# A change to a kernel

A Trainium2 kernel in raw Bass. Each change is traced through the code before it is run; then its result is given, and at the end why.

## The inputs

From the reference program:

~~~python
D_MODEL = 1024
BATCH = 1
SEQ = 512
DEPTH = 1
HEAD_DIM = 64
ATTN_SCALE = HEAD_DIM ** -0.5
SWA_Q_HEADS = 8
SWA_KV_HEADS = 2
SWA_GROUP = SWA_Q_HEADS // SWA_KV_HEADS
SWA_WINDOW = 128
SWA_BLOCK = 128
MOBA_HEADS = 8
MOBA_BLOCK = 256
MOBA_TOPK = 3
MOBA_Q_CHUNK = 32
NUM_BUCKETS = 32
MAX_EXACT = NUM_BUCKETS // 2
MAX_DISTANCE = 2048
N_ATTN_HEADS = SWA_Q_HEADS + MOBA_HEADS
SWA_Q_W = SWA_Q_HEADS * HEAD_DIM
SWA_KV_W = SWA_KV_HEADS * HEAD_DIM
MOBA_W = MOBA_HEADS * HEAD_DIM
N_BRANCHES = 2
IN_WIDTHS = (SWA_Q_W, SWA_KV_W, SWA_KV_W, MOBA_W, MOBA_W, MOBA_W, D_MODEL, D_MODEL)
IN_TOTAL = SWA_Q_W + 2 * SWA_KV_W + 3 * MOBA_W + N_BRANCHES * D_MODEL
D_FF = 4 * D_MODEL
N_MOD = 6
RMS_EPS = 1e-6
DEPTH_2 = 2
CHUNK = 64
N_A = DEPTH_2 // 2
N_B = DEPTH_2 - N_A
CONV_WIDTH = 3
N_HEADS = 16
HEAD_DIM_2 = D_MODEL // N_HEADS
D_FF_2 = -(-8 * D_MODEL // (3 * 256)) * 256
Q_BLOCK = 128
LN_EPS = 1e-5
DEEPNORM_ALPHA = (2.0 * DEPTH_2) ** 0.25
def setup_inputs(seed=0):
    out = dict(first_inputs(seed))
    for name, value in second_inputs(seed + 1).items():
        if name != "x":
            out[name + "_2"] = value
    return out
def setup_inputs(seed=0):
    import zlib
    import numpy as np
    out = dict(_drawn_inputs(seed))
    spreads = {}
    factors = {'norm1_g': 8.0,
     'norm2_g': 3.367,
     'attn_sinks': 64.0,
     'final_g': 2.922,
     'b_ada_2': 4.093,
     'w_ada_kv_2': 2.913,
     'b_ada_kv_2': 8.0,
     'w_k_2': 5.517,
     'w_f_2': 8.0,
     'b_f_2': 8.0,
     'attn_w_q_2': 5.52}
    for name, (base, spread) in spreads.items():
        noise = np.random.default_rng([zlib.crc32(name.encode()), seed]).standard_normal(out[name].shape)
        drawn = base * np.exp(spread * noise) if base else spread * noise
        out[name] = __import__('jax').numpy.asarray(drawn.astype(out[name].dtype))
    for name, factor in factors.items():
        out[name] = (out[name] * factor).astype(out[name].dtype)
    return out
~~~

## The kernel

This version passes the check below. Parts that the changes do not touch are left out, as marked.

~~~python
import math
from contextlib import ExitStack
import numpy as np
import concourse.bass as bass
from concourse import mybir
F = mybir.dt.float32
R = mybir.dt.float32r
ALU = mybir.AluOpType
ACT = mybir.ActivationFunctionType
P = 128
T = 512
D = 1024
KT = D // P
# ... lines 14 to 18 left out
QSCALE = 0.125
NW = 2
# ... lines 21 to 27 left out
for _name, _w in VECS:
# ... lines 29 to 36 stand in the diff
    n = np.maximum(dist, 0)
    nf = np.maximum(n, 1).astype(np.float32)
    large = 16 + (np.log(nf / np.float32(16)) / np.float32(math.log(128.0)) * np.float32(16)).astype(np.int32)
    return np.where(n < 16, n, np.minimum(large, 31))
def constants():
    c = np.zeros((P, NC), np.float32)
    i = np.arange(P)
    c[i, C_ID + i] = 1.0
# ... lines 45 to 51 stand in the diff
        hot[int(buckets(np.array(dist))) if ok else 32, col] = 1.0
    return c, hot
QA_BANKS = [(6, 7), (0, 4)]
class Signal:
    def __init__(self, sem):
        self.sem, self.n, self.at = sem, 0, {}
    def up(self, *event, by=1):
        self.n += by
        return self.also(*event, by=by)
    def also(self, *event, by=1):
        assert self.at.setdefault(event, self.n) == self.n, event
        return by
# ... lines 64 to 66 left out
    def wait_ge(self, signal, *event):
        if self.counting:
            return
        value = signal.at[event]
        if value > self.met.get(signal.sem.name, 0):
            self.met[signal.sem.name] = value
            self.eng.wait_ge(signal.sem, value)
# ... lines 74 to 80 left out
SLOTS = []
# ... lines 82 to 143 left out
    kind, slot = job
# ... lines 145 to 175 left out
        for _ in range(n):
# ... lines 177 to 186 left out
            steps.append(("score", tiled[0] // 4, tiled[0] % 4))
# ... lines 188 to 198 left out
    for n, kind in enumerate(kinds):
# ... lines 200 to 202 left out
        for at, step in enumerate(seq):
# ... lines 204 to 215 left out
    for _ in units:
# ... lines 217 to 220 left out
STEPS1 = attention_steps(["swa"] * 8 + ["causal"] * 8, JOBS1, [8] * 16, 4)
JOBS2 = [(f"f{w}{g}", AT_FOX + 2 * g + (w == "v")) for g in (1, 2, 3) for w in "kv"] + [("o", AT_O)]
STEPS2 = attention_steps(["causal"] * 16, JOBS2, [8] * 12 + [3] * 4, AT_FOX + 3)
# ... lines 224 to 259 left out
def build(nc, a, out_t, scratch):
    with ExitStack() as ctx:
        names = [0]
        def sb(stack, shape, dt):
            names[0] += 1
            return stack.enter_context(nc.sbuf_tensor(f"t{names[0]}", [P] + shape, dt))
        banks = ctx.enter_context(nc.psum_tensor("ps", [P, 8 * T], F))
        psum = [banks[:, T * i:T * (i + 1)] for i in range(8)]
        x_t = sb(ctx, [KT, T], F)
        raw = sb(ctx, [NRAW, 2048], F)
        WH = sb(ctx, [NW, 2048], R)
        WL = sb(ctx, [NW, 2048], R)
        H_t = sb(ctx, [2, KT, T], R)
# ... lines 273 to 279 stand in the diff
        wfr = sb(ctx, [P], F)
# ... lines 281 to 284 left out
        with ExitStack() as ph:
            ada_mem["start"] = [sb(ph, [2048], F)[:, :] for _ in range(8)]
            norm_mem["n1"] = norm_memory(ph)
            tb33 = sb(ph, [16], F)
# ... lines 289 to 296 stand in the diff
                pt1 = sb(ph, [2, 1280], R)
# ... lines 298 to 316 left out
        with ExitStack() as ph:
            room = sb(ph, [2 * KT * T], F)
            ada_mem["ffn"] = [room[:, 2048 * i:2048 * (i + 1)] for i in range(3)]
            KVf = sb(ph, [12288], R)
            norm_mem["n5"] = norm_memory(ph)
# ... lines 322 to 335 stand in the diff
            norm_mem["n7"] = norm_memory(ph)
            AC7 = [sb(ph, [2, 4, T], R) for _ in range(2)]
# ... lines 338 to 343 left out
            return t[:, 0, :, :], t[:, 1, :, :]
# ... lines 345 to 350 stand in the diff
        X = [x_t[:, k, :] for k in range(KT)]
        HH = halves(H_t)
        hq = halves(KVt[:, 0:8192].rearrange("p (s k n) -> p s k n", s=2, k=KT))
        xf = x_t[:, :, :].rearrange("p k n -> p (k n)")
        cs_first = banks[:, T:3 * T]
        blocks = [slice(i * P, (i + 1) * P) for i in range(4)]
        skew, table = scratch["skew"], scratch["table"]
        x_keep = scratch["x"][:, :].rearrange("(kt p) n -> p kt n", p=P)
        sp_b = [xf[:, 0:1280], xf[:, 1280:2560]]
# ... lines 360 to 376 stand in the diff
            return vec[:, VCOL[name] + 8 * l:VCOL[name] + 8 * l + 8]
        def mcol(v, k):
            return mods[:, v * 8 + k:v * 8 + k + 1]
        def slot_view(t, n):
            kt, w = SHAPE[SLOTS[n][0]]
            return t[:, n % NW, :].rearrange("p (kt n) -> p kt n", kt=kt)
# ... lines 383 to 407 stand in the diff
        def bias_of(st, h, q):
# ... lines 409 to 426 left out
        mm, = signals("matmul_group_done")
# ... lines 428 to 432 left out
        cst_in, vec_in, sink_in, bf_in, tab_in, hot_in, wf_in = signals(
# ... lines 434 to 438 left out
        w_hi, w_lo_d, w_lo_p = signals("weight_hi weight_lo_by_dve weight_lo_by_pool")
        a_evac, a_hi, a_norm, a_exp, a_gate = signals("act_evacuated act_hi_half act_norm_step act_probabilities act_forget")
        d_cols, d_ada, d_lo, d_evac, x_res, d_norm, d_soft, d_fox = signals(
            "dve_columns dve_ada_sum dve_lo_half dve_evacuated residual_added dve_norm_step dve_softmax_step dve_forget")
        p_lo, p_sum, p_ew, p_x, p_zero, p_fox = signals(
            "pool_lo_half pool_norm_sum pool_elementwise pool_x_scaled pool_zeroed pool_forget")
# ... lines 445 to 461 left out
        def program_pe(pe, on):
# ... lines 463 to 471 left out
            def mm3(o, wh, wl, xh, xl, first, last):
                pe.matmul(o, wh, xh, start=first, stop=False)
                pe.matmul(o, wh, xl, start=False, stop=False)
                return pe.matmul(o, wl, xh, start=False, stop=last)
# ... lines 476 to 485 left out
                    def tile(i, kt, begin, end):
                        xh, xl, ready = src(kt)
                        for signal, event in ready:
                            on.wait_ge(signal, *event)
                        if kt == 0:
                            claim(4 * bset + i)
                        c = blocks[i]
                        return mm3(psum[4 * bset + i][:, :], hi[:, kt % 4, c], lo[:, kt % 4, c], xh, xl, begin, end)
# ... lines 494 to 514 left out
                            ins.then_inc(mm.sem, mm.up("slot", n))
# ... lines 516 to 546 left out
            def score(st, h, i, bank):
                hd = heads[st][h]
                k0, _, N = score_span(hd, i)
                tok, kr = blocks[i], slice(k0, k0 + N)
# ... lines 551 to 571 stand in the diff
                claim(bank)
                for n, (i, col) in enumerate(group_blocks(hd["kind"], g)):
# ... lines 574 to 580 left out
            def weighted(st, h, j):
                hd = heads[st][h]
                kind, bank = hd["kind"], 4 + h % 2
# ... lines 584 to 594 left out
                pe.matmul(o, vl, ph, start=False, stop=j == 3, skip_group_check=True).then_inc(mm.sem, mm.up("sum", st, h, j))
# ... lines 596 to 607 left out
            def job_unit(name, n, i, u, bank, site):
                hi, lo = slot_view(WH, n), slot_view(WL, n)
# ... lines 610 to 612 left out
                if name[-2:-1] == "v" and name != "kva":
                    half, tok = u // 4, blocks[2 * i + u // 4]
# ... lines 615 to 627 left out
            def o_unit(n, k, kt, bank):
                if kt == 0:
                    slot_lo(on, n)
                    claim(bank)
# ... lines 632 to 639 stand in the diff
                if kts[-1] == 7:
# ... lines 641 to 691 left out
            on.wait_ge(a_evac, "vt")
            for j in range(4):
                ins = pe.transpose(psum[2][:, blocks[j]], vt_b[:, blocks[j]], ident)
            ins.then_inc(mm.sem, mm.up("vt"))
            freed[2] = [(d_lo, ("va", 0))]
# ... lines 697 to 705 stand in the diff
                gemm_a("w_branch_a", 0, 512 * hf, 1, of_a, 1, ("ya", hf), lambda i, hf=hf: [(d_evac, ("ya", hf, i))])
                gemm_a("w_in", 0, 3328 + 512 * hf, 2, of_h("h1"), 0, ("gb", hf), lambda i, hf=hf: [(a_evac, ("gb", hf, i))])
# ... lines 708 to 710 left out
                gemm_a("w_out", 0, 512 * hf, 2, of_tile(MG, "mg"), hf, ("wo", hf),
                       lambda i, hf=hf: [(x_res, ("wo", 4 * hf + i))], "i" if hf else "k")
# ... lines 713 to 733 left out
                gemm_a("conv_w_out_2", 0, 512 * hf, 2, of_tile(YC, "yc"), hf, ("co", hf),
                       lambda i, hf=hf: [(x_res, ("co", 4 * hf + i))])
# ... lines 736 to 784 left out
            def forget():
                claim(0)
# ... lines 787 to 793 stand in the diff
            for hf in range(2):
                gemm_a("attn_w_q_2", 0, 512 * hf, 2, lambda k: (hq[0][:, k, :], hq[1][:, k, :], [(d_lo, ("hq", k))]), hf,
# ... lines 796 to 820 left out
        def kv_free(on, name):
            if name in ("k0", "v0"):
                on.wait_ge(mm, "sum", 1, 7, 3)
            elif name in ("fk0", "fv0"):
# ... lines 825 to 848 stand in the diff
            return psum[bank][:, 0:n], pts[st][:, 0, b0:b0 + n], pts[st][:, 1, b0:b0 + n]
        def turned_free(on, st, h, g):
            if h:
                last = {"causal": g, "swa": 2 * g + 1}[heads[st][h - 1]["kind"]]
                if last < 4:
                    on.wait_ge(mm, "sum", st, h - 1, last)
        def prob(st, h, i):
            hd = heads[st][h]
            n, off = score_span(hd, i)[1], OFF[hd["kind"]][i]
# ... lines 858 to 865 stand in the diff
        H_FREE = {"h2": "end of h1", "h3": "end of h2", "h4": "end of h3", "h5": "end of h4"}
# ... lines 867 to 872 left out
        def program_act(act, on):
# ... lines 874 to 878 left out
                act.activation(WH[:, n % NW, :], raw[:, n % NRAW, :], ACT.Copy).then_inc(w_hi.sem, w_hi.up("slot", n))
# ... lines 880 to 884 left out
                act.activation(WH[:, n % NW, s], raw[:, n % NRAW, s], ACT.Copy).then_inc(w_hi.sem, w_hi.up("slot", n, c))
# ... lines 886 to 912 left out
            def modulate(site, name, k, src, A, B, fold, dst):
                bufs, order = norm_buffers(site), HALVES[site]
# ... lines 915 to 925 left out
                act.activation(dst[0][:, k, :], b, ACT.Copy).then_inc(a_hi.sem, a_hi.up(name, k))
# ... lines 927 to 929 left out
            def normed(site, name, A, B, fold, src=None):
                for k in range(KT):
                    modulate(site, name, k, src[k % 2] if src else X[k], A, B, fold, HALVES_OF.get(name, HH))
                    if name != "h5":
# ... lines 934 to 945 stand in the diff
                elif name[0] == "g":
                    k = 2 * int(name[1]) + i
                    on.wait_ge(mm, "job", n, i)
                    act.activation(sg_b[k], psum[bank][:, :], ACT.Copy).then_inc(a_evac.sem, a_evac.up("gate", k))
# ... lines 950 to 952 left out
                else:
                    kv_free(on, name)
                    on.wait_ge(mm, "job", n, i)
                    src, hi, lo = places_of_values(name, bank, i)
# ... lines 957 to 964 left out
                    act.activation(es, neg, ACT.Exp, bias=heads[st][h]["sink"]).then_inc(a_exp.sem, a_exp.up("sink", st, h))
            def attention(st, tiles_done, turns_done):
                tile, turn = tiles_done, turns_done
                for step in stage_steps[st]:
# ... lines 969 to 979 left out
                    elif what == "norm":
# ... lines 981 to 983 left out
                        act.activation(prob(st, h, 3), prob(st, h, 3), ACT.Copy, scale=stats(h)[4][:, 3:4]).then_inc(
                            a_exp.sem, a_exp.up("scaled", st, h, 3))
                    elif what == "t":
                        h, g = step[1:]
                        src, hi, lo = weights_turned(st, h, g, 2 + turn % 2)
# ... lines 989 to 991 left out
                        act.activation(hi, src, ACT.Copy).then_inc(a_hi.sem, a_hi.up("pt", st, h, g))
# ... lines 993 to 1001 stand in the diff
            for i, bank in enumerate((0, 4)):
                on.wait_ge(mm, "row", i)
                act.activation(rrow[0:16, T * i:T * (i + 1)], psum[bank][0:16, :], ACT.Copy).then_inc(
# ... lines 1005 to 1031 left out
            act.activation(vt_b, psum[7][:, :], ACT.Copy).then_inc(a_evac.sem, a_evac.up("vt"))
# ... lines 1033 to 1118 left out
            def ffn2(l, site, AC, spare, g_b, f_b):
# ... lines 1120 to 1134 left out
                for f in range(5):
# ... lines 1136 to 1153 left out
                    if f == 4:
                        for k in range(4, 8):
# ... lines 1156 to 1162 stand in the diff
            at_end("act", 5, a_hi)
# ... lines 1164 to 1166 left out
            for t in range(4):
                queries("q2", t, t, "q2", 0, t)
            take(1)
# ... lines 1170 to 1176 stand in the diff
            act.activation(e1, e1, ACT.Exp, scale=-1.0).then_inc(a_gate.sem, a_gate.up("exp"))
# ... lines 1178 to 1181 left out
            take(1)
# ... lines 1183 to 1199 stand in the diff
            attention(2, 4, 0)
# ... lines 1201 to 1222 left out
        def program_dve(dve, on):
# ... lines 1224 to 1227 left out
                    w_lo_d.sem, w_lo_d.up("slot", n))
# ... lines 1229 to 1239 left out
                ins.then_inc(d_ada.sem, d_ada.up("sum", j))
# ... lines 1241 to 1267 left out
                    d_cols.sem, d_cols.up("scale", name))
# ... lines 1269 to 1312 left out
            def normed(site, name, layer=False, tm=None, x_before=None):
                on.wait_ge(mm, site, "rs")
                for k in range(KT):
# ... lines 1316 to 1322 left out
                    if layer:
                        dve.tensor_tensor(X[k], X[k], psum[7][:, :], ALU.subtract).then_inc(
                            d_norm.sem, d_norm.up(site, "centred", k))
                        on.wait_ge(d_norm, site, "centred", k)
                    dve.tensor_tensor(dst, X[k], psum[5][:, :], ALU.mult).then_inc(
# ... lines 1328 to 1332 left out
            def low_half(lo, src, hi, *event):
# ... lines 1334 to 1346 stand in the diff
                elif name[0] == "g":
# ... lines 1348 to 1350 left out
                else:
                    src, hi, lo = places_of_values(name, bank, i)
                    low_half(lo, src, hi, name, i)
            def score(st, h, i, bank):
                hd = heads[st][h]
# ... lines 1356 to 1369 left out
                dve.tensor_scalar(neg[:, i:i + 1], mx[:, i:i + 1], hd["sink"] if hd["sink"] is not None else LOW, -1.0,
                                  ALU.max, ALU.mult).then_inc(d_soft.sem, d_soft.up("neg", st, h, i))
# ... lines 1372 to 1383 left out
            def attention(st, tiles_done, turns_done):
                tile, turn, scored = tiles_done, turns_done, 0
                for step in stage_steps[st]:
# ... lines 1387 to 1398 left out
                    elif what == "t":
                        h, g = step[1:]
                        src, hi, lo = weights_turned(st, h, g, 2 + turn % 2)
                        turn += 1
                        low_half(lo, src, hi, "pt", st, h, g)
# ... lines 1404 to 1411 stand in the diff
# ... lines 1412 to 1583 left out
                            d_evac.sem, d_evac.up("up", l, n, i))
# ... lines 1585 to 1620 left out
            def fox_cols():
# ... lines 1622 to 1624 left out
                fold("hq", cA, cB, V1, V1 + 1, g2, b2, 96)
# ... lines 1626 to 1632 stand in the diff
            normed("n5", "hq", True, x_before=last_dn(0, "n5"))
# ... lines 1634 to 1640 left out
            on.wait_ge(a_gate, "exp")
            dve.tensor_scalar(z2, e1, 2.0, None, ALU.add).then_inc(d_fox.sem, d_fox.up("plus"))
            on.wait_ge(d_fox, "plus")
            dve.reciprocal(z2, z2).then_inc(d_fox.sem, d_fox.up("recip"))
            take(1)
            for t in range(4, 8):
# ... lines 1647 to 1655 stand in the diff
            on.wait_ge(p_fox, "gate")
            dve.scalar_tensor_tensor(out=z1, in0=z1, scalar=0.0, in1=z3, op0=ALU.min, op1=ALU.subtract).then_inc(
                d_fox.sem, d_fox.up("log"))
            on.wait_ge(d_fox, "log")
# ... lines 1660 to 1670 stand in the diff
            scaled_cols("n6", cC, cD, vec8("ln1_g_2", 1), vec8("ln1_b_2", 1), p_x, "n5", 7)
# ... lines 1672 to 1690 left out
            at_end("dve", 7, d_lo)
# ... lines 1692 to 1700 stand in the diff
                if c == 3:
# ... lines 1702 to 1716 left out
                    signal.sem, signal.up("landed", j, by=16))
# ... lines 1718 to 1734 left out
            def start(st, h):
                if st == 1:
                    hd = heads[1][h]
# ... lines 1738 to 1741 left out
                    src = bass.AP(tensor=skew.tensor, offset=hd["table"] * SKEW + P - 1, ap=[[pitch, P], [1, hd["width"]]])
                    signal = bias_in[h % 2]
                    pool.dma_start(bias_b[h % 2][:, 0:hd["width"]], src).then_inc(signal.sem, signal.up("landed", h, by=16))
                    return
# ... lines 1746 to 1762 stand in the diff
                    if what == "take":
                        slot[0] += 1
                    elif what == "piece":
                        piece(step[1], step[2])
# ... lines 1767 to 1776 stand in the diff
                on.wait_ge(a_hi, "h1", k)
                pool.tensor_tensor(HH[1][:, k, :], norm_buffers("n1")[k % 2], HH[0][:, k, :].bitcast(F), ALU.subtract).then_inc(
# ... lines 1779 to 1794 left out
                ins.then_inc(p_zero.sem, p_zero.up("zero", 1, i))
# ... lines 1796 to 1801 left out
                wf_in.sem, wf_in.up("landed", by=16))
# ... lines 1803 to 1843 left out
            take(2)
# ... lines 1845 to 1855 stand in the diff
            pool.tensor_tensor(z2, e1, e1, ALU.mult).then_inc(p_fox.sem, p_fox.up("w2"))
            on.wait_ge(p_fox, "w2")
            pool.tensor_scalar(z3, z2, 2.0 / 17, 2.0 / 15, ALU.mult, ALU.add).then_inc(p_fox.sem, p_fox.up("term", 15))
            for n in range(13, 0, -2):
                on.wait_ge(p_fox, "term", n + 2)
                pool.tensor_tensor(z3, z3, z2, ALU.mult).then_inc(p_fox.sem, p_fox.up("times", n))
                on.wait_ge(p_fox, "times", n)
                pool.tensor_scalar(z3, z3, 2.0 / n, 1.0, ALU.add, ALU.mult).then_inc(p_fox.sem, p_fox.up("term", n))
            on.wait_ge(p_fox, "term", 1)
            pool.tensor_tensor(z3, z3, e1, ALU.mult).then_inc(p_fox.sem, p_fox.up("gate"))
            pool.memset(z2, 1.0).then_inc(p_fox.sem, p_fox.up("one"))
            on.wait_ge(p_fox, "gate")
# ... lines 1868 to 1877 stand in the diff
            at_end("pool", 6, p_fox)
# ... lines 1879 to 1887 left out
        def program_sp(sp, on):
            slot = [0]
            def load(n):
                kind, w, r0, c0 = SLOTS[n]
# ... lines 1892 to 1897 left out
                    signal.sem, signal.up("landed", n, by=16))
# ... lines 1899 to 1909 left out
                    signal.sem, signal.up("landed", j, by=16))
# ... lines 1911 to 1925 left out
                    x_in[hf].sem, x_in[hf].up("landed", by=16))
# ... lines 1927 to 1949 left out
                    x_in[2 + hf].sem, x_in[2 + hf].up("landed", by=16))
# ... lines 1951 to 1964 left out
            sp.dma_start(x_t[:, :, :], x_keep).then_inc(keep_in.sem, keep_in.up("landed", by=16))
# ... lines 1966 to 1983 left out
        def _(eng):
            program_pe(eng, Waits(eng, False))
        @block.scalar
        def _(eng):
            program_act(eng, Waits(eng, False))
        @block.vector
        def _(eng):
            program_dve(eng, Waits(eng, False))
        @block.gpsimd
        def _(eng):
            program_pool(eng, Waits(eng, False))
def kernel(**inputs):
# ... lines 1996 to 2000 left out
    arrays = {}
# ... lines 2002 to 2007 left out
    arrays["adakv_t"] = np.ascontiguousarray(g["w_ada_kv_2"].T)
# ... lines 2009 to 2021 stand in the diff
# ... lines 2022 to 2031 left out
    scratch = {"table": nc.dram_tensor("bias_rows", (16, ROW), F, kind="Internal").ap(),
               "skew": nc.dram_tensor("skew", (16, SKEW), F, kind="Internal").ap(),
# ... lines 2034 to 2037 left out
~~~

## The check

Each version is built for the chip and then run in the instruction-level simulator with its race detector on. The run must end, and the outputs must be finite and agree with the reference within bounds. A version can fail by a data race, a semaphore race, a deadlock, NaN or inf, wrong values, a read of memory that it has not written, or a refusal by the build. The simulator fills memory that was never written with NaN and refuses most reads of bytes that still belong to an earlier tile. The race detector takes semaphore waits and drains, with what follows from them, as order. Queue order serves between TensorE's matmuls and transposes, except in the row-tile case below; on another engine it does not order a compute instruction's write after an earlier compute instruction's read, whatever the distance. It also counts as data races, when nothing orders them, two engines on one PSUM bank and 32-partition quadrant, reads included; two matmuls from different row tiles of one tiling mode into one bank and quadrant; and two Pool instructions in which different Q7 cores both read or both write the same 16 partitions, the cores being counted from each operand's start partition. A wait on an engine's compute instruction covers its earlier compute instructions. Most reads of SBUF or PSUM bytes last written under another tensor's name are refused, padding included.

## Change 1, to the kernel above

~~~diff
--- before.py
+++ after.py
@@ -29,8 +29,8 @@
     VCOL[_name] = _n
     _n += _w
 NV = _n
-C_ID, C_ONE, C_MASK, C_HEAD = 0, 128, 256, 768
-NC = 784
+C_ID, C_ONE, C_MASK, C_HEAD, C_LOW = 0, 128, 256, 768, 784
+NC = 786
 SKEW = P * 648
 ROW = 1024
 def buckets(dist):
@@ -45,7 +45,8 @@
     c[:, C_ONE:C_ONE + P] = 1.0 / D
     j = np.arange(T)
     c[:, C_MASK:C_MASK + T] = np.where(384 + i[:, None] - j[None, :] >= 0, 0.0, NEG)
-    c[:, C_HEAD:C_HEAD + 16] = (i[:, None] % 32 == np.arange(16)[None, :])
+    c[:, C_HEAD:C_HEAD + 16] = (i[:, None] % 16 == np.arange(16)[None, :])
+    c[0:16, C_LOW], c[16:32, C_LOW + 1] = 1.0, 1.0
     hot = np.zeros((33, 1024), np.float32)
     for col, dist, ok in [(m, 511 - m, 511 - m >= 0) for m in range(640)] + \
                          [(640 + m, 255 - m, 0 <= 255 - m < 128) for m in range(384)]:
@@ -273,7 +274,7 @@
         csb = [sb(ctx, [D], F) for _ in range(2)]
         vec = sb(ctx, [NV], F)
         mods = sb(ctx, [160], F)
-        cst = sb(ctx, [2 * P + 16], F)
+        cst = sb(ctx, [2 * P + 18], F)
         cols = sb(ctx, [64], F)
         stat = sb(ctx, [2, 5, 4], F)
         small = sb(ctx, [32], F)
@@ -289,8 +290,8 @@
             hot = sb(ph, [1024], F)
             rrow = sb(ph, [1024], F)
         with ExitStack() as outer:
-            Qa = sb(outer, [2, 4, T], R)
-            Qb = sb(outer, [2, 4, T], R)
+            Qa = sb(outer, [8, T], R)
+            Qb = sb(outer, [8, T], R)
             sg_b = [sb(outer, [T], F)[:, :] for _ in range(4)]
             with ExitStack() as ph:
                 KV1 = [sb(ph, [6144], R) for _ in range(2)]
@@ -322,14 +323,13 @@
             g5_b = [sb(ph, [T], F)[:, :] for _ in range(4)]
             AC5 = [KVf[:, 4096 * i:4096 * (i + 1)].rearrange("p (s k n) -> p s k n", s=2, k=4) for i in range(2)]
             f5_b = norm_mem["n5"]["sq"]
-            wfh, wfl = KVf[:, 8192:8320], KVf[:, 8320:8448]
+            wfh, wfl = KVf[:, 8192:8448], KVf[:, 8448:8704]
         with ExitStack() as ph:
-            Q2 = sb(ph, [2, KT, T], R)
+            Q2 = sb(ph, [16, T], R)
             with ExitStack() as inner:
                 KVt = sb(inner, [12288], R)
                 pt2 = sb(inner, [2, 1280], R)
-                AFr = [sb(inner, [T], R) for _ in range(2)]
-                BF = sb(inner, [T], R)
+                QF = [sb(inner, [T], R) for _ in range(2)]
             with ExitStack() as top:
                 norm_mem["n6"] = norm_memory(top)
         with ExitStack() as ph:
@@ -345,6 +345,7 @@
         ident = cst[:, C_ID:C_ID + P]
         ones = cst[:, C_ONE:C_ONE + P]
         hmask = cst[:, 2 * P:2 * P + 16]
+        upper, lower = cst[0:32, 2 * P + 16:2 * P + 17], cst[0:32, 2 * P + 17:2 * P + 18]
         rmse, lne = cols[:, 1:2], cols[:, 2:3]
         cA, cB, cC, cD, cE, cF = (cols[:, 8 + 8 * i:16 + 8 * i] for i in range(6))
         col4 = cols[:, 56:64]
@@ -360,17 +361,20 @@
         bias_b = [xf[:, 2560:3072], xf[:, 3072:3584]]
         vt_b = X[7]
         AF = xf[:, 2560:3072]
-        z1, z2, z3 = (xf[0:16, 512 * i:512 * (i + 1)] for i in range(3))
-        fr = xf[0:16, 3072:3584]
-        e1 = xf[0:16, 3584:4096]
+        z1, z2, z3 = (xf[0:32, 512 * i:512 * (i + 1)] for i in range(3))
+        fr = xf[0:32, 3072:3584]
+        e1 = xf[0:32, 3584:4096]
         maskT = xf[:, 3584:4096]
-        fF = xf[0:16, 1536:2048]
-        fhi = KVt[:, 8448:8960]
+        fF = xf[0:32, 1536:2048]
+        fhi = KVt[:, 8704:9216]
         KV2 = [KVt[:, 6144 * i:6144 * (i + 1)] for i in range(2)]
         def k_view(b):
             return b[:, 0:4096].rearrange("p (s h n) -> p s h n", s=2, h=4)
         def v_view(b):
             return b[:, 4096:6144].rearrange("p (s t n) -> p s t n", s=2, t=4)
+        def forget_cols(t):
+            return t.rearrange("p (k a n) -> p k a n", k=KT, a=2)
+        gate_cols = wfr[:, :].rearrange("p (k a n) -> p k a n", k=KT, a=1).broadcast_to([P, KT, 2, 16])
         def mod8(v):
             return mods[:, 8 * v:8 * v + 8]
         def vec8(name, l=0):
@@ -383,25 +387,29 @@
         V0, V1 = 6, 12
         def head1(h):
             if h < 8:
-                t, g = h % 4, h // 4
+                t, g = h // 2, h // 4
                 kv = KV1[0]
-                return dict(kind="swa", sink=small[:, h:h + 1], q=(Qa[:, 0, t, :], Qa[:, 1, t, :]), qt=("qa", t),
-                            k=(k_view(kv)[:, 0, g, :], k_view(kv)[:, 1, g, :]), kt=("ka", g), zero=0,
+                return dict(kind="swa", sink=small[:, h:h + 1], q=Qa[:, h, :], qt=("qa", t),
+                            out=(Qa[:, 2 * t, :], Qa[:, 2 * t + 1, :]),
+                            k=(k_view(kv)[:, 0, g, :], k_view(kv)[:, 1, 2 * g + h % 2, :]), kt=("ka", g), zero=0,
                             v=lambda j: (v_view(kv)[:, 0, j, 0:P], v_view(kv)[:, 1, j, 0:P]), vt=[("va", 0)],
-                            r0=64 * g, table=h, width=256)
+                            r0=64 * (h % 2), s0=64 * g, table=h, width=256)
             g, n = (h - 8) // 4, h % 4
             t, kv, c = 2 * g + n // 2, KV1[(g + 1) % 2], blocks[n // 2]
-            return dict(kind="causal", sink=None, q=(Qb[:, 0, t, :], Qb[:, 1, t, :]), qt=("qb", t),
+            return dict(kind="causal", sink=None, q=Qb[:, h - 8, :], qt=("qb", t),
+                        out=(Qb[:, 2 * t, :], Qb[:, 2 * t + 1, :]),
                         k=(k_view(kv)[:, 0, n, :], k_view(kv)[:, 1, n, :]), kt=(f"k{(g + 1) % 2}", n), zero=(g + 1) % 2,
                         v=lambda j: (v_view(kv)[:, 0, j, c], v_view(kv)[:, 1, j, c]),
-                        vt=[(f"v{(g + 1) % 2}", p) for p in range(2)], r0=64 * (n % 2), table=8 + 4 * g + n, width=512)
+                        vt=[(f"v{(g + 1) % 2}", p) for p in range(2)], r0=64 * (n % 2), s0=64 * (n % 2),
+                        table=8 + 4 * g + n, width=512)
         def head2(h):
             g, n = h // 4, h % 4
             t, kv, c = 2 * g + n // 2, KV2[g % 2], blocks[n // 2]
-            return dict(kind="causal", sink=None, q=(Q2[:, 0, t, :], Q2[:, 1, t, :]), qt=("q2", t),
+            return dict(kind="causal", sink=None, q=Q2[:, h, :], qt=("q2", t),
+                        out=(Q2[:, 2 * t, :], Q2[:, 2 * t + 1, :]),
                         k=(k_view(kv)[:, 0, n, :], k_view(kv)[:, 1, n, :]), kt=(f"fk{g}", n), zero=g % 2,
                         v=lambda j: (v_view(kv)[:, 0, j, c], v_view(kv)[:, 1, j, c]),
-                        vt=[(f"fv{g}", p) for p in range(2)], r0=64 * (n % 2))
+                        vt=[(f"fv{g}", p) for p in range(2)], r0=64 * (n % 2), s0=64 * (n % 2))
         heads = {1: [head1(h) for h in range(16)], 2: [head2(h) for h in range(16)]}
         stage_steps = {1: STEPS1, 2: STEPS2}
         pts = {1: pt1, 2: pt2}
@@ -551,21 +559,19 @@
                 claim(bank)
                 on.wait_ge(d_lo, *hd["qt"])
                 on.wait_ge(d_lo, *hd["kt"])
-                if st == 1 and 4 <= h < 8:
-                    on.wait_ge(d_lo, "out", 1, h - 4)
-                if (st, hd["zero"]) == (2, 0):
-                    on.wait_ge(d_evac, "zero", 2, 0)
+                o = psum[bank][:, 0:N]
+                pe.matmul(o, hd["q"][:, tok], hd["k"][0][:, kr], start=True, stop=False)
+                q = hd["q"]
+                if st == 2:
+                    q = QF[h % 2]
+                    on.wait_ge(p_fox, "af", h)
+                    if hd["zero"]:
+                        on.wait_ge(p_fox, "bf", 1)
+                    else:
+                        on.wait_ge(a_gate, "bf", 0)
                 else:
-                    on.wait_ge(p_zero, "zero", st, hd["zero"])
-                o = psum[bank][:, 0:N]
-                pe.matmul(o, hd["q"][0][:, tok], hd["k"][0][:, kr], start=True, stop=False)
-                pe.matmul(o, hd["q"][1][:, tok], hd["k"][0][:, kr], start=False, stop=False)
-                ins = pe.matmul(o, hd["q"][0][:, tok], hd["k"][1][:, kr], start=False, stop=st == 1)
-                if st == 2:
-                    on.wait_ge(p_fox, "af", h)
-                    on.wait_ge(a_gate, "bf")
-                    ins = pe.matmul(o, AFr[h % 2][:, tok], BF[:, kr], start=False, stop=True)
-                ins.then_inc(mm.sem, mm.up("score", st, h, i))
+                    on.wait_ge(p_zero, "zero", 1, hd["zero"])
+                pe.matmul(o, q[:, tok], hd["k"][1][:, kr], start=False, stop=True).then_inc(mm.sem, mm.up("score", st, h, i))
                 freed[bank] = [(d_soft, ("top", st, h, i))]
             def transposes(st, h, g, bank):
                 hd = heads[st][h]
@@ -632,8 +638,8 @@
                 for h in (2 * kt, 2 * kt + 1):
                     on.wait_ge(d_lo, "out", 2, h)
                 c = blocks[k % 2]
-                return mm3(psum[bank][:, :], slot_view(WH, n)[:, kt, c], slot_view(WL, n)[:, kt, c], Q2[:, 0, kt, :],
-                           Q2[:, 1, kt, :], kt == 0, kt == 7)
+                return mm3(psum[bank][:, :], slot_view(WH, n)[:, kt, c], slot_view(WL, n)[:, kt, c], Q2[:, 2 * kt, :],
+                           Q2[:, 2 * kt + 1, :], kt == 0, kt == 7)
             def o_tile(n, k, kts, bank):
                 for kt in kts:
                     ins = o_unit(n, k, kt, bank)
@@ -697,9 +703,9 @@
             attention(1, "h1", 6, 1)
             at_end("pe", 1, mm)
             def of_a(k):
-                return Qa[:, 0, k, :], Qa[:, 1, k, :], [(d_lo, ("out", 1, k)), (d_lo, ("out", 1, k + 4))]
+                return Qa[:, 2 * k, :], Qa[:, 2 * k + 1, :], [(d_lo, ("out", 1, 2 * k)), (d_lo, ("out", 1, 2 * k + 1))]
             def of_b(k):
-                return Qb[:, 0, k, :], Qb[:, 1, k, :], [(d_lo, ("out", 1, 8 + 2 * k)), (d_lo, ("out", 1, 9 + 2 * k))]
+                return Qb[:, 2 * k, :], Qb[:, 2 * k + 1, :], [(d_lo, ("out", 1, 8 + 2 * k)), (d_lo, ("out", 1, 9 + 2 * k))]
             for hf in range(2):
                 if hf:
                     gemm_a("w_in", 0, 2304 + 512, 2, of_h("h1"), 0, ("ga", 1), lambda i: [(a_evac, ("ga", 1, i))])
@@ -787,7 +793,7 @@
                 on.wait_ge(d_lo, "wf")
                 for k in range(KT):
                     on.wait_ge(d_lo, "h5", k)
-                    ins = mm3(psum[0][0:16, :], wfh[:, 16 * k:16 * k + 16], wfl[:, 16 * k:16 * k + 16], HH[0][:, k, :],
+                    ins = mm3(psum[0][0:32, :], wfh[:, 32 * k:32 * k + 32], wfl[:, 32 * k:32 * k + 32], HH[0][:, k, :],
                               HH[1][:, k, :], k == 0, k == 7)
                 ins.then_inc(mm.sem, mm.up("forget"))
                 freed[0] = [(a_gate, ("logit",))]
@@ -825,24 +831,37 @@
                 on.wait_ge(mm, "end", "q")
             elif name in ("fk1", "fv1"):
                 on.wait_ge(mm, "end", "q")
-                on.wait_ge(a_gate, "fF")
-                on.wait_ge(d_fox, "lo")
+                on.wait_ge(d_fox, "sum rows")
             elif name in ("fk2", "fv2", "fk3", "fv3"):
                 on.wait_ge(mm, "sum", 2, 4 * int(name[2]) - 5, 3)
+        own = [slice(0, 64), slice(64, 128)]
         def halves_of_keys(name, bank, i):
             kv = k_view(KV1[0] if name == "ka" else kv_of[name])
             for odd in range(2):
-                r, n = slice(64 * odd, 64 * odd + 64), 2 * i + odd
-                yield n, psum[bank][r, :], kv[r, 0, n, :], kv[r, 1, n, :]
+                n = 2 * i + odd
+                his = [kv[own[p], 0, n, :] for p in (odd, 1 - odd)]
+                if name == "ka":
+                    los = [(kv[own[p], 1, 2 * n + p, :], kv[own[p], 0, n, :]) for p in range(2)]
+                else:
+                    los = [(kv[own[odd], 1, n, :], his[0])]
+                yield n, psum[bank][own[odd], :], his, los
+        def halves_of_queries(name, t):
+            q = {"qa": Qa, "qb": Qb, "q2": Q2}[name]
+            for odd in range(2):
+                yield own[odd], q[own[odd], 2 * t + odd, :], q[own[1 - odd], 2 * t + odd, :]
         def places_of_values(name, bank, pair):
             vv = v_view(kv_of[name])
             src = psum[bank][:, :].rearrange("p (t n) -> p t n", t=2)
             return src, vv[:, 0, 2 * pair:2 * pair + 2, :], vv[:, 1, 2 * pair:2 * pair + 2, :]
         def zero_places(kv):
-            for s in range(2):
-                for odd in range(2):
-                    r = slice(0, 64) if odd else slice(64, 128)
-                    yield k_view(kv)[r, s, odd::2, :].bitcast(F)
+            for odd in range(2):
+                yield k_view(kv)[own[1 - odd], 1, odd::2, :].bitcast(F)
+        def gate_places(kv):
+            for odd in range(2):
+                r = 64 * (1 - odd)
+                yield r, k_view(kv)[r:r + 32, 1, odd::2, :], k_view(kv)[r + 32:r + 64, 1, odd::2, :]
+        def twice(rows):
+            return rows.rearrange("p (a n) -> p a n", a=1).broadcast_to([32, 2, T])
         def weights_turned(st, h, g, bank):
             kind = heads[st][h]["kind"]
             n, b0 = len(group_blocks(kind, g)) * P, TBASE[kind][TGROUPS[kind][g][0]]
@@ -858,8 +877,6 @@
             return sp_b[h % 2][:, off:off + n]
         def stats(h):
             return [stat[:, h % 2, q, :] for q in range(5)]
-        def of_queries(name):
-            return {"qa": Qa, "qb": Qb, "q2": Q2}[name]
         HALVES = {s: [(f"h{s[1]}", k) for k in range(KT)] for s in ("n1", "n2", "n3", "n4", "n6")}
         HALVES["n5"] = [("hq", k) for k in range(KT)] + [("h5", k) for k in range(KT)]
         HALVES_OF = {"hq": hq}
@@ -934,12 +951,15 @@
                         next_piece(k)
             def queries(name, t, bank, *event):
                 on.wait_ge(mm, *event)
-                act.activation(of_queries(name)[:, 0, t, :], psum[bank][:, :], ACT.Copy, scale=QSCALE).then_inc(
-                    a_hi.sem, a_hi.up(name, t))
+                for rows, hi, lo in halves_of_queries(name, t):
+                    ins = act.activation(hi, psum[bank][rows, :], ACT.Copy, scale=QSCALE)
+                ins.then_inc(a_hi.sem, a_hi.up(name, t))
             def keys(name, bank, n, i):
                 on.wait_ge(mm, "job", n, i)
-                for k, src, hi, lo in halves_of_keys(name, bank, i):
-                    act.activation(hi, src, ACT.Copy).then_inc(a_hi.sem, a_hi.up(name, k))
+                for k, src, his, los in halves_of_keys(name, bank, i):
+                    for hi in his:
+                        ins = act.activation(hi, src, ACT.Copy)
+                    ins.then_inc(a_hi.sem, a_hi.up(name, k))
             def evacuate(name, n, i, bank):
                 if name[0] == "q":
                     queries(name[:2], 2 * int(name[2]) + i, bank, "job", n, i)
@@ -993,9 +1013,9 @@
                     elif what == "out":
                         h = step[1]
                         hd = heads[st][h]
-                        r = slice(hd["r0"], hd["r0"] + 64)
+                        r, s = slice(hd["r0"], hd["r0"] + 64), slice(hd["s0"], hd["s0"] + 64)
                         on.wait_ge(mm, "sum", st, h, 3)
-                        act.activation(hd["q"][0][r, :], psum[4 + h % 2][r, :], ACT.Copy).then_inc(
+                        act.activation(hd["out"][0][r, :], psum[4 + h % 2][s, :], ACT.Copy).then_inc(
                             a_hi.sem, a_hi.up("out", st, h))
             on.wait_ge(c_in[0], "landed")
             act.activation(ada_mem["start"][7][:, 0:D], csb[0][:, :], ACT.Sigmoid).then_inc(a_norm.sem, a_norm.up("silu", 0))
@@ -1156,7 +1176,7 @@
                             square(site, k, x_res, "dn", l, 5, k)
             on.wait_ge(wf_in, "landed")
             stage_end(on, 4, "pe", "dve", "pool")
-            act.activation(wfh, wfr[:, :], ACT.Copy).then_inc(a_hi.sem, a_hi.up("wf"))
+            act.activation(forget_cols(wfh), gate_cols, ACT.Copy).then_inc(a_hi.sem, a_hi.up("wf"))
             ffn2(0, "n5", AC5, 7, g5_b, f5_b)
             root("n5", True, lne)
             normed("n5", "hq", cA, cB, ("fold", "hq"))
@@ -1170,7 +1190,7 @@
             on.wait_ge(mm, "forget")
             on.wait_ge(bf_in, "landed")
             on.wait_ge(keep_out, "stored")
-            act.activation(z1, psum[0][0:16, :], ACT.Identity, bias=small[0:16, 8:9]).then_inc(a_gate.sem, a_gate.up("logit"))
+            act.activation(z1, psum[0][0:32, :], ACT.Identity, bias=small[0:32, 8:9]).then_inc(a_gate.sem, a_gate.up("logit"))
             on.wait_ge(a_gate, "logit")
             act.activation(e1, z1, ACT.Abs).then_inc(a_gate.sem, a_gate.up("abs"))
             on.wait_ge(a_gate, "abs")
@@ -1183,17 +1203,11 @@
             for i in range(2):
                 evacuate("fk0", AT_FOX, i, 6 + i)
             on.wait_ge(d_fox, "sums")
-            act.activation(fhi[0:16, :], fr, ACT.Copy).then_inc(a_gate.sem, a_gate.up("fhi"))
-            on.wait_ge(a_gate, "fhi")
-            act.activation(fF, fhi[0:16, :].bitcast(F), ACT.Copy).then_inc(a_gate.sem, a_gate.up("fF"))
-            on.wait_ge(a_gate, "fF")
-            on.wait_ge(p_fox, "ones of AF")
-            on.wait_ge(p_fox, "ones of BF")
-            act.activation(AF[0:16, :], fF, ACT.Copy)
-            on.wait_ge(d_fox, "lo")
-            act.activation(AF[32:48, :], z3, ACT.Copy)
-            act.activation(BF[64:80, :], fF, ACT.Copy, scale=-1.0)
-            act.activation(BF[96:112, :], z3, ACT.Copy, scale=-1.0).then_inc(a_gate.sem, a_gate.up("bf"))
+            act.activation(fhi[0:32, :], fr, ACT.Copy).then_inc(a_gate.sem, a_gate.up("fhi"))
+            on.wait_ge(d_fox, "sum rows")
+            for r, one, gates in gate_places(KV2[0]):
+                ins = act.activation(gates, twice(AF[0:32, :]), ACT.Copy, scale=-1.0)
+            ins.then_inc(a_gate.sem, a_gate.up("bf", 0))
             take(1)
             for i in range(2):
                 evacuate("fv0", AT_FOX + 1, i, 6 + i)
@@ -1334,13 +1348,17 @@
                 on.wait_ge(a_hi, *event)
                 dve.tensor_tensor(lo, src, hi.bitcast(F), ALU.subtract).then_inc(d_lo.sem, d_lo.up(*event))
             def queries(name, t, bank):
-                Q = of_queries(name)
                 on.wait_ge(a_hi, name, t)
-                dve.scalar_tensor_tensor(out=Q[:, 1, t, :], in0=psum[bank][:, :], scalar=QSCALE, in1=Q[:, 0, t, :].bitcast(F),
-                                         op0=ALU.mult, op1=ALU.subtract).then_inc(d_lo.sem, d_lo.up(name, t))
+                for rows, hi, lo in halves_of_queries(name, t):
+                    ins = dve.scalar_tensor_tensor(out=lo, in0=psum[bank][rows, :], scalar=QSCALE, in1=hi.bitcast(F),
+                                                   op0=ALU.mult, op1=ALU.subtract)
+                ins.then_inc(d_lo.sem, d_lo.up(name, t))
             def keys(name, bank, i):
-                for k, src, hi, lo in halves_of_keys(name, bank, i):
-                    low_half(lo, src, hi, name, k)
+                for k, src, his, los in halves_of_keys(name, bank, i):
+                    on.wait_ge(a_hi, name, k)
+                    for lo, hi in los:
+                        ins = dve.tensor_tensor(lo, src, hi.bitcast(F), ALU.subtract)
+                    ins.then_inc(d_lo.sem, d_lo.up(name, k))
             def evacuate(name, i, bank):
                 if name[0] == "q":
                     queries(name[:2], 2 * int(name[2]) + i, bank)
@@ -1404,8 +1422,8 @@
                     elif what == "out":
                         h = step[1]
                         hd = heads[st][h]
-                        r = slice(hd["r0"], hd["r0"] + 64)
-                        low_half(hd["q"][1][r, :], psum[4 + h % 2][r, :], hd["q"][0][r, :], "out", st, h)
+                        r, s = slice(hd["r0"], hd["r0"] + 64), slice(hd["s0"], hd["s0"] + 64)
+                        low_half(hd["out"][1][r, :], psum[4 + h % 2][s, :], hd["out"][0][r, :], "out", st, h)
             for i, v in enumerate((0.0, RMS_EPS, LN_EPS)):
                 ins = dve.memset(cols[:, i:i + 1], v)
             ins.then_inc(d_cols.sem, d_cols.up("eps"))
@@ -1626,7 +1644,7 @@
                 on.wait_ge(p_x, "n4", 7)
                 fold("h5", cC, cD, 18, 19, g2, b2, 144)
                 scaled_cols("n5", cE, cF, g2, b2, p_x, "n3", 7)
-            low_half(wfl, wfr[:, :], wfh, "wf")
+            low_half(forget_cols(wfl), gate_cols, forget_cols(wfh), "wf")
             ffn2(0, "n5", AC5, f5_b, 48, "n4", fox_cols)
             for j in ADA_REST["ffn"]:
                 ada_sum(j)
@@ -1647,9 +1665,6 @@
                 queries("q2", t, t)
             at_end("dve", "q", d_lo)
             on.wait_ge(mm, "end", "q")
-            for v in zero_places(KV2[0]):
-                ins = dve.memset(v, 0.0)
-            ins.then_inc(d_evac.sem, d_evac.up("zero", 2, 0))
             take(1)
             for i in range(2):
                 evacuate("fk0", i, 6 + i)
@@ -1660,11 +1675,19 @@
             on.wait_ge(p_fox, "one")
             dve.tensor_tensor_scan(fr, z2, z1, 0.0, ALU.mult, ALU.add).then_inc(d_fox.sem, d_fox.up("sums"))
             on.wait_ge(a_gate, "fhi")
-            dve.tensor_tensor(z3, fr, fhi[0:16, :].bitcast(F), ALU.subtract).then_inc(d_fox.sem, d_fox.up("lo"))
+            dve.tensor_tensor(z3, fr, fhi[0:32, :].bitcast(F), ALU.subtract).then_inc(d_fox.sem, d_fox.up("lo"))
+            on.wait_ge(d_fox, "lo")
+            dve.tensor_scalar(z3, z3, lower, 1.0, ALU.mult, ALU.mult).then_inc(d_fox.sem, d_fox.up("lower rows"))
+            on.wait_ge(d_fox, "lower rows")
+            on.wait_ge(p_fox, "ones of AF")
+            for r in (0, 64):
+                dve.scalar_tensor_tensor(out=AF[r:r + 32, :], in0=fhi[0:32, :].bitcast(F), scalar=upper, in1=z3, op0=ALU.mult,
+                                         op1=ALU.add).then_inc(d_fox.sem, d_fox.up("sum rows", r))
+            d_fox.also("sum rows")
             take(1)
             for i in range(2):
                 evacuate("fv0", i, 6 + i)
-            on.wait_ge(a_gate, "bf")
+            on.wait_ge(a_gate, "bf", 0)
             attention(2, 4, 0)
             at_end("dve", 6, d_lo)
             fold("h6", cA, cB, V1 + 3, V1 + 4, vec8("ln1_g_2", 1), vec8("ln1_b_2", 1), 96)
@@ -1692,9 +1715,10 @@
             ffn2(1, "n7", AC7, f7_b, 96, "n6", lambda: None)
             normed("n7", None, True, x_before=last_dn(1, "n7"))
         def program_pool(pool, on):
-            slot = [0]
+            slot, last_piece = [0], []
             def piece(n, c):
                 s = slice(512 * c, 512 * c + 512)
+                last_piece[:] = [n, c]
                 on.wait_ge(w_hi, "slot", n, c)
                 pool.tensor_tensor(WL[:, n % NW, s], raw[:, n % NRAW, s], WH[:, n % NW, s].bitcast(F), ALU.subtract).then_inc(
                     w_lo_p.sem, w_lo_p.up("slot", n, c))
@@ -1746,17 +1770,24 @@
                 if h >= 2:
                     on.wait_ge(mm, "score", 2, h - 2, 3)
                 on.wait_ge(cst_in, "landed")
-                on.wait_ge(a_gate, "bf")
+                on.wait_ge(d_fox, "sum rows")
+                mine, other = own[h % 2], own[1 - h % 2]
+                on.wait_ge(a_hi, "q2", h // 2)
                 on.wait_ge(p_fox, "ones of BF")
-                pool.tensor_scalar(AFr[h % 2][:, :], AF, hmask[:, h:h + 1], 1.0, ALU.mult, ALU.mult).then_inc(
+                if last_piece:
+                    on.wait_ge(w_lo_p, "slot", *last_piece)
+                pool.tensor_copy(QF[h % 2][mine, :], Q2[mine, h, :]).then_inc(p_fox.sem, p_fox.up("queries", h))
+                on.wait_ge(p_fox, "queries", h)
+                pool.tensor_scalar(QF[h % 2][other, :], AF[other, :], hmask[other, h:h + 1], 1.0, ALU.mult, ALU.mult).then_inc(
                     p_fox.sem, p_fox.up("af", h))
+                on.wait_ge(p_fox, "af", h)
                 if h == 1:
                     kv_free(on, "fk1")
-                    on.wait_ge(p_fox, "af", 1)
-                    for v in zero_places(KV2[1]):
-                        ins = pool.memset(v, 0.0)
-                    ins.then_inc(p_zero.sem, p_zero.up("zero", 2, 1))
-                    on.wait_ge(p_zero, "zero", 2, 1)
+                    for r, one, gates in gate_places(KV2[1]):
+                        pool.memset(one.bitcast(F), 1.0)
+                        ins = pool.tensor_scalar(gates, twice(AF[r:r + 32, :]), -1.0, 1.0, ALU.mult, ALU.mult)
+                    ins.then_inc(p_fox.sem, p_fox.up("bf", 1))
+                    on.wait_ge(p_fox, "bf", 1)
             def attention(st):
                 for step in stage_steps[st]:
                     what = step[0]
@@ -1767,10 +1798,10 @@
                     elif what == "start":
                         start(st, step[1])
             pool.dma_start(cst[:, 0:2 * P], a["consts"][:, 0:2 * P]).then_inc(cst_in.sem, cst_in.up("ones", by=16))
-            pool.dma_start(hmask, a["consts"][:, C_HEAD:C_HEAD + 16]).then_inc(cst_in.sem, cst_in.up("landed", by=16))
+            pool.dma_start(cst[:, 2 * P:2 * P + 18], a["consts"][:, C_HEAD:C_HEAD + 18]).then_inc(cst_in.sem, cst_in.up("landed", by=16))
             pool.dma_start(vec[:, :], a["vecs"]).then_inc(vec_in.sem, vec_in.up("landed", by=16))
             pool.dma_start(small[:, 0:8], a["sinks"]).then_inc(sink_in.sem, sink_in.up("landed", by=16))
-            pool.dma_start(small[0:16, 8:9], a["b_f"]).then_inc(bf_in.sem, bf_in.up("landed", by=16))
+            pool.dma_start(small[0:32, 8:9], a["b_f"]).then_inc(bf_in.sem, bf_in.up("landed", by=16))
             pool.dma_start(tb33[0:32, :], a["rel_bias"]).then_inc(tab_in.sem, tab_in.up("landed", by=16))
             pool.dma_start(hot[0:33, :], a["hot"]).then_inc(hot_in.sem, hot_in.up("landed", by=16))
             def low(k):
@@ -1845,11 +1876,10 @@
             for k in range(KT):
                 rescale("n5", "h5", k, cE, cF)
             on.wait_ge(keep_out, "stored")
-            pool.memset(AF, 0.0).then_inc(p_fox.sem, p_fox.up("no AF"))
-            on.wait_ge(p_fox, "no AF")
-            for r in (64, 96):
-                ins = pool.memset(AF[r:r + 16, :], 1.0)
+            for r in (32, 96):
+                ins = pool.memset(AF[r:r + 32, :], 1.0)
             ins.then_inc(p_fox.sem, p_fox.up("ones of AF"))
+            on.wait_ge(p_fox, "ones of AF")
             on.wait_ge(d_fox, "recip")
             pool.tensor_tensor(e1, e1, z2, ALU.mult).then_inc(p_fox.sem, p_fox.up("w"))
             on.wait_ge(p_fox, "w")
@@ -1868,10 +1898,8 @@
             pool.dma_start(maskT, a["consts"][:, C_MASK:C_MASK + T]).then_inc(mask_in.sem, mask_in.up("landed", by=16))
             stage_end(on, "q", "pe", "act", "dve")
             on.wait_ge(p_fox, "one")
-            pool.memset(BF[:, :].bitcast(F), 0.0).then_inc(p_fox.sem, p_fox.up("no BF"))
-            on.wait_ge(p_fox, "no BF")
-            for r in (0, 32):
-                ins = pool.memset(BF[r:r + 16, :].bitcast(F), 1.0)
+            for r, one, gates in gate_places(KV2[0]):
+                ins = pool.memset(one.bitcast(F), 1.0)
             ins.then_inc(p_fox.sem, p_fox.up("ones of BF"))
             take(4)
             attention(2)
@@ -2009,13 +2037,9 @@
     arrays["vecs"] = np.ascontiguousarray(np.concatenate([cols(g[n].reshape(-1)) for n, _ in VECS], axis=1))
     arrays["consts"], arrays["hot"] = constants()
     arrays["sinks"] = np.ascontiguousarray(np.broadcast_to(g["attn_sinks"], (P, 8)))
-    arrays["b_f"] = np.ascontiguousarray(g["b_f_2"].reshape(16, 1))
+    arrays["b_f"] = np.ascontiguousarray(np.tile(g["b_f_2"].reshape(16, 1), (2, 1)))
     arrays["rel_bias"] = np.ascontiguousarray(g["rel_bias"])
-    order = np.concatenate([np.arange(64) + 64 * (t + 4 * two) for t in range(4) for two in range(2)])
-    w_in = g["w_in"][0]
-    arrays["w_in"] = np.ascontiguousarray(np.concatenate([w_in[:, order], w_in[:, 512:]], axis=1))
-    arrays["w_branch_a"] = np.ascontiguousarray(g["w_branch_a"][0][order])
-    for n in ("w_branch_b", "w_out", "w_mlp_in", "w_mlp_out", "conv_w_in_2", "conv_w_out_2", "attn_w_q_2", "attn_w_o_2"):
+    for n in ("w_in", "w_branch_a", "w_branch_b", "w_out", "w_mlp_in", "w_mlp_out", "conv_w_in_2", "conv_w_out_2", "attn_w_q_2", "attn_w_o_2"):
         arrays[n] = np.ascontiguousarray(g[n][0])
     for n in ("w_k_2", "w_v_2", "w_f_2"):
         arrays[n] = np.ascontiguousarray(g[n])
~~~

### Trace

1. Hunks in order.
- Constants: C_LOW and NC=786; the head mask becomes i%16; `cst` widens to 2P+18.
- Qa, Qb, Q2 become per-head `[8,T]`, `[8,T]`, `[16,T]`. AFr and BF go; QF (two of `[T]`) arrives.
- `wfh`, `wfl` widen to 256 columns; `fhi` moves to KVt 8704:9216.
- `z1..e1` and `fF` have 32 rows. `upper`, `lower`, `gate_cols` and `forget_cols` are new.
- Heads gain `out` and `s0`. The score becomes two matmuls instead of three or four.
- The output projections read tiles 2k and 2k+1. `forget` writes 32 rows.
- `kv_free`, the half, zero and gate places, and the ACT, DVE and Pool programs follow. Host arrays lose the reordering.

2. Space. QF replaces AFr plus BF: 2 x 2048 bytes against 3 x 2048. `cst` grows 8 bytes. The total shrinks in the inner scope, and Q sizes are unchanged (2·4·T = 8·T). The few bytes of growth elsewhere are small.

3. Score algebra. For head h of parity p, `own[p]` of Q[h] holds q_hi and the other half holds q_lo. For keys, `kv[own[odd],0,n]` and `kv[own[1-odd],0,n]` both hold k_hi. The first matmul gives q_hi·k_hi + q_lo·k_hi. The second uses k slot 1: own half k_lo, other half zero in stage 1, giving q_hi·k_lo. All three products are present.

4. "ka" heads. Head h has g=h//4 and low tile 2g+h%2. `los` for n=i*2+odd writes `kv[own[p],1,2n+p]` for p in 0,1: own half p of tile 2n+p, with n=g. Head h with p=h%2 therefore finds k_lo in `own[h%2]`. The reference `kv[own[p],0,n]` is hi in that half, written by ACT for both p. `zero_places` for odd clears `own[1-odd]` of tiles odd::2, so tile 2n+0 is cleared in its upper half and tile 2n+1 in its lower. These are complementary. All four low tiles exist (`h=4`). The bank source `psum[bank][own[odd]]` and out half p differ in partition start. A DVE `tensor_tensor` with in0 in PSUM at quadrant 0 or 2 and in1 in SBUF is not two SBUF inputs, so no hang clause applies.

5. Does the zeroing cover KV1's low tiles before use? The waits on `("zero", 1, hd["zero"])` remain. Heads of swa use KV1[0], zero=0. k1, with g+1, uses KV1[(g+1)%2]; h=8..11 gives KV1[1], zero 1. Heads 12 to 15 reuse KV1[0] as k0, where `los` writes only `own[odd]` of tile n, odd = n%2. The zeros in `own[1-n%2]` survive from the start, because "ka" wrote only `own[p]` of tile 2n+p, which is the same half. The hi tiles are overwritten in both halves for n=0..3.

6. Is a query's pair order right? `halves_of_queries` yields (own[odd], q[own[odd],2t+odd], q[own[1-odd],2t+odd]). ACT writes hi from `psum[own[odd]]`, DVE lo from the same source into the other half, in1 = hi. In `scalar_tensor_tensor`, in0 is PSUM and in1 SBUF, with out in another quadrant, which needs no equality. The stage 1 swa query tile t=h//2 holds heads 2t and 2t+1, natural order, since the host permutation is dropped. Old t=h%4 with `order` placed heads t and t+4 together, so removal matches.

7. Outputs. `out=(Qa[:,2t],Qa[:,2t+1])`, rows r0=64*(h%2), sums in psum rows s0=64g (swa). Writing `Qa[own[h%2],2t]` with hi and `2t+1` with lo overwrites queries of heads 2t and 2t+1. Head h=2t may finish while head 2t+1 still needs its own query. Head 0 writes `Qa[0:64,0]` and `Qa[0:64,1]`; tile 1 is head 1's query, whose rows 0:64 are its q_lo. Is head 1's score done before head 0's "out"? The old code had the same sharing for causal heads: heads 2t and 2t+1 shared one tile but different rows, with zeros in the keys masking the other half, so no value conflict there except NaN. Here the write destroys rows 0:64 of head 1's query, and a PE read of it must precede the write.

8. The order of steps decides this. ACT "out" of head h waits `mm "sum", st, h, 3`. PE program order places head h+1's score either before or after sum(h,3). The banks give a hint: weighted uses `4 + h % 2`, stats are by h%2, `sp_b[h%2]`, and Pool's start waits score h-2, so two heads are in flight and scores run ahead. `attention_steps` is left out. If score(h+1,·) precedes sum(h,3) on PE, the wait covers it, because a wait on a compute instruction covers the engine's earlier compute instructions. The removed `if st == 1 and 4 <= h < 8: on.wait_ge(d_lo, "out", 1, h - 4)` concerned sharing between h and h-4, now absent.

9. What do the printed lines say of the interleave? `steps.append(("score", tiled[0] // 4, tiled[0] % 4))` counts score tiles independently of the head loop, which is a run-ahead schedule. `turned_free` for head h waits on sum of h-1, so turns of h happen while h-1 sums finish, and turns of h need all score tiles of h. The `[8] * 16` parameter may be a lead; with 4 score tiles a head, scores would then run up to 8 tiles (two heads) ahead. For stage 2 the lists are `[8] * 12 + [3] * 4`. These may be job counts instead; the lines are left out, and the order is consistent with a software pipeline where head h+1 is scored before head h is summed.

10. Stage 2 also has the QF copy: Pool's `tensor_copy(QF[mine], Q2[mine,h])`. Head 2t's "out" writes `Q2[own[0],2t]` and `Q2[own[0],2t+1]`. Head 2t+1 copies `own[1]` rows, disjoint. For head 2t its copy precedes its scores through "af". Head 2t+1's "out" writes `own[1]` of tiles 2t and 2t+1 after its sum. Only the first matmul depends on step 8.

11. Gate rows, stage 2. AF rows: 0:32 and 64:96 hold `fhi*upper + z3*lower`, so rows 0-15 hi and 16-31 lo; rows 32:64 and 96:128 are one. `hmask` with i%16==h picks rows h, 16+h, 32+h and 48+h of each half. Keys: `gate_places` gives gates at r:r+32 = -F (hi, lo) and ones at r+32:r+64, for r=64*(1-odd) in tiles odd::2. Contraction yields F_i·1 (rows hi, lo in AF at 0:32) against key rows 0:32 = -F. That is F_i·(-F_j), a product. The key side therefore needs ones at r:r+32.

12. Correction to step 11. The generator is unpacked `for r, one, gates in gate_places(...)`, so r:r+32 takes ones and r+32:r+64 takes -F hi and lo. The contraction is then (F hi + F lo)·1 + 1·(-F hi - F lo), as wanted. All 64 rows of the other half are written, so no unwritten key byte is read.

13. Who orders those rows? For KV2[0], ACT waits "sum rows" and increments `("bf", 0)`. Pool's ones precede `("af", h)`, which PE waits for. For KV2[1], PE waits `("bf", 1)`. Later groups fk2 and fk3 write low halves only in `own[odd]`, so gates persist.

14. `fhi` at 8704 clears `wfl`, which ends at 8704, and lies in KV2[1]; "fk1" and Pool's gates wait "sum rows", after which DVE has read `fhi`.

15. Pool cores counted from the start partition: the copy into `QF[mine]` starts at 64 for odd h. `last_piece` is awaited before it, "queries" between the two writes, "af" after, and "bf" 1 after the gates. The gate loop writes 64:96, 96:128, 0:32 and 32:64, all disjoint. The AF memset at 32 lost "no AF". The preceding rescales work on X, which AF overlays; `keep_out "stored"` stands between, though the store's own wait is unprinted.

16. DVE now reads `upper` and `lower`, which land with `cst_in "landed"`. The printed DVE block has no wait on it; earlier DVE lines and paths through other engines are left out. This is an open exposure.

17. Step 8 again. Earlier causal heads 2t and 2t+1 shared a whole query tile, and the full 128-row score read of 2t+1 met the output write of 2t with no "out" wait. That version passes, so the schedule puts score(2t+1) before sum(2t,3) there. The swa heads come from the same generator, which supports the same order.

18. `forget` writes `psum[0][0:32]`, and ACT reads 32 rows with a bias of 32 rows loaded by DMA. DVE inputs `fhi`, `z3` and `upper` all start in quadrant 0.

19. Weighing. No printed line yields wrong values, and the algebra holds. The riskiest new access is the output overwriting the neighbour's query, closed by `on.wait_ge(mm, "sum", st, h, 3)` given the schedule. The residual danger is a race on `upper`/`lower` or in the swa order. The forecast is a pass.

Verdict before the run: it passes the check (chance of passing: 66 in 100).

### Result

The version passed the check. It also gave the right result on a Trainium2 chip.

## Why change 1 passed

A near version failed with a data race:

~~~text
RaceCondition: Serialization hazard (Pool instruction with Q7 core 0 reading SBUF partitions 64-79 then Pool instruction with Q7 core 4 reading SBUF partitions 64-79): the earlier instruction is Pool instruction #222 and engine Pool is only synchronized with Pool instructions through #220 when the current instruction issues; two Q7 cores both reading, or both writing, the same 16 SBUF partitions at the same time can corrupt data and hang the Pool engine (seen on trn2 hardware). Make the Pool engine wait for the earlier instruction's completion before it issues the current one.
Earlier instruction:
[cut]
~~~

From that version to this one:

~~~diff
--- before.py
+++ after.py
@@ -1716,7 +1716,8 @@
             normed("n7", None, True, x_before=last_dn(1, "n7"))
         def program_pool(pool, on):
-            slot, pool_last = [0], ["ones of BF"]
+            slot, last_piece = [0], []
             def piece(n, c):
                 s = slice(512 * c, 512 * c + 512)
+                last_piece[:] = [n, c]
                 on.wait_ge(w_hi, "slot", n, c)
                 pool.tensor_tensor(WL[:, n % NW, s], raw[:, n % NRAW, s], WH[:, n % NW, s].bitcast(F), ALU.subtract).then_inc(
@@ -1773,18 +1774,19 @@
                 mine, other = own[h % 2], own[1 - h % 2]
                 on.wait_ge(a_hi, "q2", h // 2)
-                on.wait_ge(p_fox, *pool_last)
+                on.wait_ge(p_fox, "ones of BF")
+                if last_piece:
+                    on.wait_ge(w_lo_p, "slot", *last_piece)
                 pool.tensor_copy(QF[h % 2][mine, :], Q2[mine, h, :]).then_inc(p_fox.sem, p_fox.up("queries", h))
                 on.wait_ge(p_fox, "queries", h)
                 pool.tensor_scalar(QF[h % 2][other, :], AF[other, :], hmask[other, h:h + 1], 1.0, ALU.mult, ALU.mult).then_inc(
                     p_fox.sem, p_fox.up("af", h))
-                pool_last[:] = ["af", h]
+                on.wait_ge(p_fox, "af", h)
                 if h == 1:
                     kv_free(on, "fk1")
-                    on.wait_ge(p_fox, "af", 1)
                     for r, one, gates in gate_places(KV2[1]):
                         pool.memset(one.bitcast(F), 1.0)
                         ins = pool.tensor_scalar(gates, twice(AF[r:r + 32, :]), -1.0, 1.0, ALU.mult, ALU.mult)
                     ins.then_inc(p_fox.sem, p_fox.up("bf", 1))
-                    pool_last[:] = ["bf", 1]
+                    on.wait_ge(p_fox, "bf", 1)
             def attention(st):
                 for step in stage_steps[st]:
~~~

The change adds Pool instructions that work on a half or a quarter of the partitions. The rule, from the check text and the message, is that Q7 cores are counted from the operand's start partition, and two cores may not both read, or both write, the same 16 partitions without a completion wait. `AF[other, :]` for even h, `Q2[mine, h, :]` for odd h and `AF[r:r + 32, :]` at r=64 start at 64, so core 0 serves 64-79. A piece's `tensor_tensor` over all 128 partitions uses core 4 there.

`on.wait_ge(p_fox, "af", h)` and `on.wait_ge(p_fox, "bf", 1)`, issued at once, hold any following piece. `on.wait_ge(w_lo_p, "slot", *last_piece)` holds the half copy behind the previous piece.

The near version remembered its last such instruction in `pool_last` and waited for that one only before the next copy, so a piece in between had no wait on its completion. Its message has core 0 reading 64-79 first, then core 4. It does not name the pair. Likely the first is a gate `tensor_scalar` at r=64 (two instructions after `("af", 1)`, which would fit #222 against #220) or an `af` instruction, and the second a piece. The opposite order, piece then copy, which `last_piece` closes, is not in the message, and no run shown here tests it alone.

The trace in hindsight. Step 15 decided it: it counts cores from the start partition and lists `last_piece`, "queries", "af" and "bf" 1. The order in the message is closed by the "af" and "bf" 1 waits; "queries" stands in both versions. It did not name the piece's full-width `tensor_tensor` as the partner, and step 19 ranked the output overwrite as riskiest instead. Step 11's placing of the gates at r:r+32, and the product it draws from that, are false, and step 12 corrects them properly. Steps 8, 9 and 17 rest on the left-out `attention_steps`; that the swa order matches the causal order was inference. The pass settles that, and step 16's `upper`/`lower` doubt, for the simulator's detector: no race was reported. The unprinted waits stay unseen.

To carry over. When Pool instructions on a partition range starting at 64 are put among full-width Pool instructions, count the Q7 cores from each operand's start and check for a completion wait on both sides of each, including before unrelated pieces interleaved by the schedule.
